# A change to a kernel

A Trainium2 kernel in raw Bass. Each change is traced through the code before it is run; then its result is given, and at the end why.

## The inputs

From the reference program:

~~~python
D_MODEL = 2048
BATCH = 1
SEQ = 256
DEPTH = 1
MIX_WIDTH = D_MODEL
GDN_WIDTH = MIX_WIDTH // 2
GDN_HEAD_DIM = 128
GDN_HEADS = GDN_WIDTH // GDN_HEAD_DIM
GDN_CHUNK = 64
CONV_WIDTH = 4
RG_WIDTH = MIX_WIDTH - GDN_WIDTH
RG_BLOCKS = 8
RG_BLOCK_DIM = RG_WIDTH // RG_BLOCKS
LRU_C = 8.0
N_GROUPS = 4
EXPERTS_PER_GROUP = 8
N_EXPERTS = N_GROUPS * EXPERTS_PER_GROUP
TOP_K = 2
EXPERT_FF = D_MODEL // 4
NORM_EPS = 1e-6
IN_COLS = 4 * GDN_WIDTH + 2 * GDN_HEADS + 2 * RG_WIDTH
kernel_name = "hymba_gdn_rglru_hmoe_block"
~~~

The reference program's inputs, by name, type and shape:

~~~text
x: float32 [1, 256, 2048]
norm_mix_w: float32 [1, 2048]
w_in: float32 [1, 2048, 6160]
gdn_conv_w: float32 [1, 4, 3072]
gdn_a_log: float32 [1, 8]
gdn_dt_bias: float32 [1, 8]
gdn_norm_w: float32 [1, 128]
rg_conv_w: float32 [1, 4, 1024]
rg_conv_b: float32 [1, 1024]
rg_w_rgate: float32 [1, 8, 128, 128]
rg_b_rgate: float32 [1, 1024]
rg_w_igate: float32 [1, 8, 128, 128]
rg_b_igate: float32 [1, 1024]
rg_lambda: float32 [1, 1024]
rg_norm_w: float32 [1, 1024]
w_out: float32 [1, 2048, 2048]
norm_ffn_w: float32 [1, 2048]
router_w_group: float32 [1, 2048, 4]
router_b_group: float32 [1, 4]
router_w_expert: float32 [1, 2048, 32]
router_b_expert: float32 [1, 32]
expert_w1: float32 [1, 32, 2048, 512]
expert_w3: float32 [1, 32, 2048, 512]
expert_w2: float32 [1, 32, 512, 2048]
norm_final_w: float32 [2048]
~~~

## The kernel

This version passes the check below. Parts that the changes do not touch are left out, as marked.

~~~python
from contextlib import ExitStack
import numpy as np
import concourse.bass as bass
from concourse import mybir
F32 = mybir.dt.float32
F32R = mybir.dt.float32r
I32 = mybir.dt.int32
BF16 = mybir.dt.bfloat16
U32 = mybir.dt.uint32
ALU = mybir.AluOpType
ACT = mybir.ActivationFunctionType
AX = mybir.AxisListType
P = 128
D = 2048
T = 256
NT = T // P
KD = D // P
NH = 8
HD = 128
TAPS = 4
GW = NH * HD
NG = 4
EG = 8
NE = NG * EG
FF = 512
FC = FF // P
SLOTS = 64
PIECE = 2048
RING = 3
COMB = (6, 7, 0, 1)
WOUT = [(n, c) for n in range(4) for c in (0, 2)] + [(n, c) for n in range(4) for c in (1, 3)]
LEVELS = 7
EPS = 1e-6
QSCALE = float(HD) ** -0.5
GELU_C = 0.044715
GELU_S = 0.7978845608028654
HD2 = D // 2
NP = NE // 2
QUAD = 4
NQUAD = NE // QUAD
C_ID = 0
C_BIG = C_ID + P
C_LV = C_BIG + P
C_TRI = C_LV + LEVELS * P
C_ONE = C_TRI + P
C_IO = C_ONE + P
C_GRP = C_IO + SLOTS
C_SEL = C_GRP + NE
C_END = C_SEL + 16
Q_CONV = 0
Q_RGC = 12
Q_CB = 16
Q_BR = 17
Q_BI = 18
Q_LAM = 19
Q_RGN = 20
Q_NG = 21
Q_OFF = 23
Q_BETA = 24
NQ = 26
def constants():
    c = np.zeros((P, C_END), np.float32)
    j, i = np.meshgrid(np.arange(P), np.arange(P), indexing="ij")
    c[:, C_ID:C_ID + P] = j == i
    c[:, C_BIG:C_BIG + P] = (j > i) * -1.0e30
    for l in range(LEVELS):
        b = 1 << l
        c[:, C_LV + l * P:C_LV + (l + 1) * P] = (j // (2 * b) == i // (2 * b)) & (j // b % 2 == 0) & (i // b % 2 == 1)
    c[:, C_TRI:C_TRI + P] = j < i
    c[:, C_ONE:C_ONE + P] = 1
    c[:, C_IO:C_IO + SLOTS] = np.arange(SLOTS)
    c[:, C_GRP:C_GRP + NE] = np.arange(NE) // EG
    c[:16, C_SEL:C_SEL + 16] = np.eye(16)
    return c
class Link:
    def __init__(self, eng, sem):
        self.eng, self.sem, self.base, self.n = eng, sem, 0, 0
    def __call__(self, ins):
        ins.then_inc(self.sem, 1)
        self.n += 1
        self.eng.wait_ge(self.sem, self.base + self.n)
        return ins
    def enter(self, turn, per):
        if not isinstance(self.base, int) or self.n:
            self.start = self.base + self.n
        else:
            self.start = self.base
        self.base, self.n, self.per = self.start + turn * per, 0, per
    def leave(self, turns):
        assert self.n == self.per, f"{self.sem} per body: {self.n}, not {self.per}"
        self.base, self.n = self.start + turns * self.per, 0
PER_DVE = 21
def build(nc, ins, out, slots=SLOTS):
    (x, norm_mix_w, w_in, gdn_conv_w, gdn_a_log, gdn_dt_bias, gdn_norm_w, rg_conv_w, rg_conv_b, rg_w_rgate,
     rg_b_rgate, rg_w_igate, rg_b_igate, rg_lambda, rg_norm_w, w_out, norm_ffn_w, router_w_group,
     router_b_group, router_w_expert, router_b_expert, expert_w1, expert_w3, expert_w2, norm_final_w, const) = ins
    with ExitStack() as ctx:
        def sb(name, shape, dt=F32):
            return ctx.enter_context(nc.sbuf_tensor(name, shape, dt))
        def sem(name):
            return ctx.enter_context(nc.semaphore(name))
        bank = [ctx.enter_context(nc.psum_tensor(f"bank{i}", [P, 512], F32)) for i in range(8)]
        with ExitStack() as rounded:
            def sbr(name, shape):
                return rounded.enter_context(nc.sbuf_tensor(name, shape, F32R))
            parts = sbr("act_parts", [P, 2, KD, T])
            wparts = sbr("w_parts", [P, RING, 2, PIECE])
            sbr("ew5_r", [P, 4096])
            fw_r = sbr("fw_r", [P, 6 * 2048])
            sbr("hT_r", [P, KD * T])
            sbr("mixT_r", [P, KD * T])
            cst_r = sbr("cst_r", [P, C_END])
            ye_r = sbr("ye_r", [P, 2, 1024])
            misc_r = sbr("misc_r", [P, 2688])
        ew = sb("ew", [P, 6, 4096])
        fw = sb("fw", [P, 6 * 2048])
        hT = sb("hT", [P, KD, T])
        mixT = sb("mixT", [P, KD, T])
        cst = sb("cst", [P, C_END])
        ye = sb("ye", [P, 2, 1024])
        misc = sb("misc", [P, 2688])
        class Region:
            def __init__(self, ap, size):
                self.ap, self.size, self.at = ap, size, 0
            def take(self, *dims):
                n = int(np.prod(dims))
                a = self.ap[:, self.at:self.at + n]
                self.at += n
                assert self.at <= self.size, (self.at, self.size)
                if len(dims) == 1:
                    return a
                names = "abcd"[:len(dims)]
                return a.rearrange(f"p ({' '.join(names)}) -> p {' '.join(names)}", **dict(zip(names, dims)))
        raw = fw[:, 0:RING * PIECE].rearrange("p (s n) -> p s n", s=RING)
        R1 = Region(ew[:, 5, :], 4096)
        R1b = Region(hT[:, :, :].rearrange("p a b -> p (a b)"), 4096)
        R2 = Region(ye[:, :, :].rearrange("p a b -> p (a b)"), 2048)
        R3 = Region(misc[:, :], 2688)
        cq = R1.take(3, T)
        th = R1.take(3, T)
        A = R1.take(2, 3, P)
        Dk = R1.take(3, P)
        vt = R1.take(NT, P)
        yv = R1.take(3, P)
        sq = R1.take(2, T)
        atm = R1b.take(LEVELS, NT, P)
        tt = R1b.take(2, NT, P)
        pm = R1b.take(NT, P)
        on = R1b.take(NT, P)
        dg = R1b.take(NT, P)
        sqy = R1b.take(T)
        yb = R1b.take(T)
        xc = R2.take(T)
        gg = R2.take(T)
        sz = R2.take(T)
        zr = R2.take(T)
        lru = R3.take(6, T)
        thz = R3.take(T)
        xr = R3.take(T)
        gl2 = R3.take(T)
        rgw = R3.take(2, P)
        prm = sb("prm", [P, NQ, NH])
        pc = sb("pc", [P, NQ])
        ph = sb("ph", [P, NQ])
        gnw = sb("gnw", [P, 1])
        mixw = sb("mixw", [P, KD])
        ffnw = sb("ffnw", [P, KD])
        sums = sb("sums", [P, NT, 4])
        k1 = sb("k1", [P, NT])
        wk = sb("wk", [P, NT])
        cqc = sb("cqc", [P, NT])
        ysum = sb("ysum", [P, NT])
        rk = sb("rk", [P, NT])
        sdk = sb("sdk", [P, NT])
        oss = sb("oss", [P, NT])
        fr = sb("fr", [P, 4])
        fi = sb("fi", [P, 4])
        rgp = sb("rgp", [P, 1])
        bigm = sb("bigm", [P, P], BF16)
        idb = sb("idb", [P, P], BF16)
        eps_c = sb("eps_c", [P, 2])
        stat = sb("stat", [P, 8])
        rows = sb("rows", [16, 3, P])
        rsel = sb("rsel", [16, 3, P])
        xn = mixT[:, :, :].rearrange("p (t k) i -> p t (k i)", t=NT)
        R0 = Region(fw[:, RING * PIECE:], 6144)
        junk = R0.take(D)
        wba = R0.take(KD, 16)
        vec = R0.take(2, P)
        bar = R0.take(12, T)
        tkn = R0.take(4, NT, 16)
        lamt = R0.take(6, NH)
        par16 = R0.take(4)
        cmask = R0.take(T)
        x2 = fw[:, 8192:12288].rearrange("p (t d) -> p t d", t=NT)
        hn_hi = [fw_r[:, D:2 * D], fw_r[:, 2 * D:3 * D]]
        hn_lo = [misc_r[:, 0:D], fw_r[:, 0:D]]
        wfin = fw[:, 0:D]
        rw = fw[:, 6144:6144 + KD * 36].rearrange("p (k n) -> p k n", k=KD)
        rb = fw[:, 6720:6756]
        R4 = Region(fw[:, 6756:8192], 1436)
        junk1 = R4.take(P)
        R4.at = 0
        lg = R4.take(NT, 8)
        le = R4.take(NT, NE)
        lm = R4.take(NT, NE)
        oh = R4.take(2, NT, NE)
        cnt = R4.take(4)
        m8 = R4.take(NT, 8)
        i8 = R4.take(NT, 8)
        gts = R4.take(NT, 8)
        slot = R4.take(NT, NE + 2)
        gate = R4.take(NT, NE)
        gcol = R4.take(NT, 2)
        i8u = sb("i8u", [P, NT, 8], U32)
        nrounds = sb("nrounds", [P, 1], I32)
        ffnp = sb("ffnp", [P, KD])
        gs = sb("gs", [P, QUAD])
        tri_one = sb("tri_one", [P, 2 * P], BF16)
        ohs = sb("ohs", [P, NT, NE], BF16)[:, :, :]
        gq = sb("gq", [P, NT, 2, 3])[:, :, :, :]
        R5 = Region(ew[:, 0, :], 4096)
        ewp = [ew[:, 5, :], mixT[:, :, :].rearrange("p a b -> p (a b)"), ew[:, 3, :], ew[:, 4, :], ew[:, 2, :],
               ew[:, 1, :]]
        y_hi = ye_r[:, :, :]
        hs = R5.take(FF)
        eth = R5.take(FC, SLOTS)
        gT = R5.take(FC, SLOTS)
        R5.take(NT, 2, 3 * SLOTS)
        R5r = Region(parts[:, 0].rearrange("p a b -> p (a b)"), 4096)
        R5r.at = R5.at - NT * 2 * 3 * SLOTS
        pickr = R5r.take(NT, 2, 3 * SLOTS)
        pick = pickr.bitcast(F32)
        placeT = R5r.take(2, 2, T)
        y_lo = [R5r.take(1024), cst_r[:, C_BIG:C_BIG + 1024]]
        xT = hT[:, :, :]
        junk2 = fw[:, D:2 * D]
        junk3 = fw[:, 7600:8112]
        ident = cst[:, C_ID:C_ID + P]
        ones = cst[:, C_ONE:C_ONE + P]
        FIRST = (0, 1, 4, 5, 6, 0, 1, 4)
        s_cst = sem("s_cst")
        s_x = sem("s_x")
        s_vec = sem("s_vec")
        s_wba = sem("s_wba")
        s_win = [sem(f"s_win{b}") for b in range(RING)]
        s_high = sem("s_high")
        s_restD = sem("s_restD")
        s_hH = sem("s_hH")
        s_hL = sem("s_hL")
        s_mixH = sem("s_mixH")
        s_mixL = sem("s_mixL")
        s_mixLP = sem("s_mixLP")
        s_x2e = sem("s_x2e")
        s_wfin = sem("s_wfin")
        s_rgw = sem("s_rgw")
        s_init = sem("s_init")
        s_vecT = sem("s_vecT")
        s_xss = sem("s_xss")
        s_xh = sem("s_xh")
        s_xT = sem("s_xT")
        s_hT = sem("s_hT")
        s_hTa = sem("s_hTa")
        s_ba = sem("s_ba")
        s_bath = sem("s_bath")
        s_barow = sem("s_barow")
        s_lex = sem("s_lex")
        s_par = sem("s_par")
        s_alog = sem("s_alog")
        s_tokT = sem("s_tokT")
        s_prm = sem("s_prm")
        s_proj = sem("s_proj")
        s_conv = sem("s_conv")
        s_th = sem("s_th")
        s_silu = sem("s_silu")
        s_evac = sem("s_evac")
        s_rx = sem("s_rx")
        s_gsq = sem("s_gsq")
        s_gv = sem("s_gv")
        s_gth = sem("s_gth")
        s_gate = sem("s_gate")
        s_sel = sem("s_sel")
        s_gb = sem("s_gb")
        s_rgmm = sem("s_rgmm")
        s_ri = sem("s_ri")
        s_la = sem("s_la")
        s_a = sem("s_a")
        s_m2 = sem("s_m2")
        s_mu = sem("s_mu")
        s_y = sem("s_y")
        s_kk = sem("s_kk")
        s_sq2 = sem("s_sq2")
        s_ssm = sem("s_ssm")
# ... lines 294 to 325 left out
        l_dve = sem("l_dve")
# ... lines 327 to 380 left out
        BLOCK_COL = [0, GW, 2 * GW, 3 * GW, 4 * GW + 2 * NH, 5 * GW + 2 * NH]
# ... lines 382 to 384 left out
        CAP = slots
        @block.sync
        def _(sp):
# ... lines 388 to 405 left out
            def slot_free(g):
                sp.wait_ge(s_restD, g - RING + 1)
            def load_block(h, b):
                sp.dma_start(raw[:, b % RING].rearrange("p (k n) -> p k n", k=KD),
                             w_in_v[:, :, bass.ds(h * P + BLOCK_COL[b], P)]).then_inc(s_win[b % RING], 16)
            def load_rg(h):
                sp.dma_start(rgw[:, 0, :], rg_w_rgate[0, h]).then_inc(s_rgw, 16)
                sp.dma_start(rgw[:, 1, :], rg_w_igate[0, h]).then_inc(s_rgw, 16)
# ... lines 414 to 436 left out
            def load_expert(e, piece):
                half, which = piece // 2, piece % 2
                if piece < 4:
                    src = (expert_w1, expert_w3)[which][0, e].rearrange("(p c k) n -> p c (k n)", p=P, c=2)[:, half]
                else:
                    src = expert_w2[0, e].rearrange("(p c k) n -> p c (k n)", p=P, c=2)[:, which]
                sp.dma_start(ewp[piece], src).then_inc(s_ew[piece], 16)
# ... lines 444 to 450 left out
            sp.wait_ge(s_nr, 1)
            rounds = sp.value_load(nrounds[0:1, 0:1], min_val=1, max_val=T // CAP)
            with sp.Fori(0, rounds) as r:
                with sp.Fori(1, NE) as e:
# ... lines 455 to 470 left out
        def _(pe):
            def mm(o, l, r, start, stop):
                return nc.tensor.matmul(o, l, r, start=start, stop=stop, skip_group_check=True)
            def tr(o, i, n=P):
                return nc.tensor.transpose(o, i, ident[0:n, 0:n])
# ... lines 476 to 495 left out
            def wait_piece(g):
                pe.wait_ge(s_restD, g + 1)
# ... lines 498 to 521 left out
            def values(h):
                pe.wait_ge(s_aq, h + 1)
                pe.wait_ge(s_silu, h * 3 + 3)
                for t in range(NT):
                    l = tr(bank[5][:, t * P:(t + 1) * P], cq[:, 2, t * P:(t + 1) * P])
                l.then_inc(s_vT, 1)
            def gates(h):
                pe.wait_ge(s_rgw, h * 32 + 32)
                pe.wait_ge(s_rx, h + 1)
                pe.wait_ge(s_D, h + 1)
                mm(bank[6][:, 0:T], rgw[:, 0, :], xc, True, True)
                mm(bank[6][:, T:], rgw[:, 1, :], xc, True, True).then_inc(s_rgmm, 1)
            def decay_rows(h):
                pe.wait_ge(s_sel, h + 1)
                mm(bank[6][:, 0:3 * P], cst[0:16, C_ONE:C_ONE + P], rsel[:, :, :].rearrange("p a b -> p (a b)"),
                   True, False)
                mm(bank[6][:, 0:P], idb[:, :], bigm[:, :], False, False)
                mm(bank[6][:, 2 * P:3 * P], idb[:, :], bigm[:, :], False, True).then_inc(s_gb, 1)
            def norms(h):
                pe.wait_ge(s_on, h + 1)
                for t in range(NT):
                    l = tr(bank[7][:, T + t * P:T + (t + 1) * P], on[:, t, :])
                l.then_inc(s_oT, 1)
                pe.wait_ge(s_dg, h + 1)
                mm(bank[6][:, 0:T], ones, dg.rearrange("p t i -> p (t i)"), True, True).then_inc(s_rb, 1)
# ... lines 547 to 591 left out
            def square_sums(h):
                pe.wait_ge(s_sqy, h + 1)
                for t in range(NT):
                    l = mm(bank[4][:, T + 4 + t:T + 5 + t], sqy[:, t * P:(t + 1) * P], ones[:, 0:1], True, True)
                l.then_inc(s_ssy, 1)
# ... lines 597 to 612 left out
                def fill(n):
                    for _ in range(n):
                        next(steps, None)
# ... lines 616 to 637 left out
            def early():
                pe.wait_ge(s_evac, NH * 6)
                for m in range(8):
                    if m < 2:
                        pe.wait_ge(s_mixL, m + 1)
                    elif m % 2 == 0:
                        pe.wait_ge(s_x2e, m // 2)
                    yield from wo(m, bank[0:2], m % 2 == 0, m % 2 == 1)
            steps = early()
            share = iter((0, 3, 3, 5, 5, 2, 3, 2, 3, 3, 3, 2, 3, 3, 3, 3, 2))
            def fill_w(n):
                for _ in range(next(share)):
                    next(steps)
# ... lines 651 to 657 left out
            def transposes(n):
                pe.wait_ge(s_x2, n + 1)
                for k in range(4):
                    for t in range(NT):
                        l = tr(bank[2 * n + k // 2][:, (k % 2 * NT + t) * P:(k % 2 * NT + t + 1) * P],
                               x2[:, t, (4 * n + k) * P:(4 * n + k + 1) * P])
                l.then_inc(s_h2mm, 1)
            def logits(n):
                if n == 0:
                    pe.wait_ge(s_rws, 1)
                pe.wait_ge(s_h2T, n + 1)
                for k in range(4 * n, 4 * n + 4):
                    for t in range(NT):
                        l = mm(bank[t][:, 0:NG + NE], hT[:, k, t * P:(t + 1) * P], rw[:, k, :],
                               k == 0, k == KD - 1)
                return l
# ... lines 674 to 702 left out
            def transposes_last(t):
                pe.wait_ge(s_x3, t + 1)
                for k in range(4):
                    l = tr(bank[6 + t][:, k * P:(k + 1) * P], x2[:, t, (12 + k) * P:(13 + k) * P])
                l.then_inc(s_h2l, 1)
            def logits_last(t):
                pe.wait_ge(s_h2T, 4 + t)
                for k in range(12, 16):
                    l = mm(bank[t][:, 0:NG + NE], hT[:, k, t * P:(t + 1) * P], rw[:, k, :], False, k == KD - 1)
                l.then_inc(s_lgt, 1)
# ... lines 713 to 734 left out
            pe.wait_ge(s_nr, 1)
            rounds = pe.value_load(nrounds[0:1, 0:1], min_val=1, max_val=T // CAP)
            def gather_group(o, g):
                for c in range(2):
                    for lo in range(2):
                        for t in range(NT):
                            k = 2 * g + c
                            l = mm(o[:, c * T:(c + 1) * T], (hn_lo if lo else hn_hi)[t][:, k * P:(k + 1) * P],
                                   pickr[:, t, :, 0:P], lo == 0 and t == 0, lo == 1 and t == NT - 1)
                l.then_inc(s_xg, 1)
            def gate_slots():
                for pair in range(2):
                    at = pair * 4
                    for to, rows, cols in ((slice(at, at + 4, 3), slice(0, P), slice(0, 3, 2)),
                                           (slice(at + 1, at + 3), slice(SLOTS, SLOTS + P), slice(0, 2))):
                        for t in range(NT):
                            l = mm(bank[7][:, to], pick[:, t, pair, rows], gq[:, t, pair, cols], t == 0, t == NT - 1)
                l.then_inc(s_gsm, 1)
            def gather_first(n, r):
                pe.wait_ge(s_pick, n + 1)
                pe.wait_ge(s_turn, r + 1)
                for g in range(5):
                    gather_group(bank[FIRST[g]], g)
            def gather_second(n):
                for g in range(5, 8):
                    if g == 6:
                        pe.wait_ge(s_xeA, n * 4 + 1)
                    else:
                        pe.wait_ge(s_xeD, n * 4 + (1 if g == 5 else 2))
                    gather_group(bank[FIRST[g]], g)
                pe.wait_ge(s_gq0, 1)
                gate_slots()
# ... lines 767 to 789 left out
            def places(n, first):
                if not first:
                    for t in range(NT):
                        pe.wait_ge(s_add[t], n * 8)
                for pair in range(2):
                    for v in range(2):
                        for t in range(NT):
                            l = tr(bank[6 + pair][:, (v * NT + t) * P:(v * NT + t + 1) * P],
                                   pick[:, t, pair, v * SLOTS:v * SLOTS + P])
                l.then_inc(s_placeT_mm, 1)
            def quad(n, q, first, last):
                for j in range(QUAD):
                    e = pe.snap(n * QUAD + j)
                    for half in range(2):
# ... lines 804 to 810 left out
                        for k in range(KD // 2):
                            for which in range(2):
                                l = mm(bank[2][which * 64:which * 64 + 64, :],
                                       xT[:, half * 8 + k, j * SLOTS:(j + 1) * SLOTS],
                                       ewp[half * 2 + which].rearrange("p (k n) -> p k n", n=FF)[:, k, :],
                                       half == 0 and k == 0, half == 1 and k == KD // 2 - 1)
# ... lines 817 to 855 left out
        def _(act):
# ... lines 857 to 873 left out
            def high(g, slot, use, halves=(0, 1)):
                act.wait_ge(s_win[slot], use * 16)
                if not (isinstance(g, int) and g < RING):
                    act.wait_ge(s_proj, g - RING + 1)
                for i in halves:
                    cols = slice(i * PIECE // 2, (i + 1) * PIECE // 2)
                    act.activation(wparts[:, slot, 0, cols], raw[:, slot, cols], ACT.Copy).then_inc(s_high, 1)
# ... lines 881 to 890 left out
            def evac(h, b):
                act.wait_ge(s_proj, h * 6 + b + 1)
                src = bank[b % 2][:, 0:T]
                if b == 3:
                    act.activation(thz, src, ACT.Tanh, scale=0.5)
                act.activation((th[:, 0], th[:, 1], th[:, 2], zr, xr, gg)[b], src, ACT.Copy).then_inc(s_evac, 1)
            def tanh_half(h, b):
                act.wait_ge(s_conv, h * 3 + b + 1)
                act.activation(th[:, b], cq[:, b], ACT.Tanh, scale=0.5).then_inc(s_th, 1)
            def squares(h):
                act.wait_ge(s_silu, h * 3 + 2)
                act.activation(sq.rearrange("p b i -> p (b i)"), cq[:, 0:2, :].rearrange("p b i -> p (b i)"),
                               ACT.Square).then_inc(s_sq2, 1)
            def decays(h):
                act.wait_ge(s_gb, h + 1)
                for q, bias in ((0, Q_NG), (1, Q_OFF), (2, Q_NG + 1)):
                    l = act.activation(Dk[:, q], bank[6][:, q * P:(q + 1) * P], ACT.Exp, bias=pc[:, bias:bias + 1])
                l.then_inc(s_D, 1)
            def out_squares(h):
                act.wait_ge(s_o, h + 1)
                for t in range(NT):
                    l = act.activation(junk1, bank[7][:, t * P:(t + 1) * P], ACT.Square, accum_out=oss[:, t:t + 1])
                    link(l)
            def roots(h):
                act.wait_ge(s_w, h + 1)
                for t in range(NT):
                    act.activation(fr[:, t:t + 1], oss[:, t:t + 1], ACT.Sqrt, scale=1.0 / HD, bias=cqc[:, t:t + 1])
                act.wait_ge(s_k1, h + 2)
                act.activation(fr[:, 2:4], ysum[:, :], ACT.Sqrt).then_inc(s_rt, 1)
            def scaled(h):
                act.wait_ge(s_f, h + 1)
                for t in range(NT):
                    l = act.activation(on[:, t, :], bank[7][:, t * P:(t + 1) * P], ACT.Copy, scale=fi[:, t:t + 1])
                l.then_inc(s_on, 1)
                for t in range(NT):
                    l = act.activation(dg[:, t, :], ident, ACT.Copy, scale=fi[:, 2 + t:3 + t])
                l.then_inc(s_dg, 1)
            def values(h):
                act.wait_ge(s_vT, h + 1)
                act.wait_ge(s_sdk, h + 1)
                for t in range(NT):
                    l = act.activation(vt[:, t, :], bank[5][:, t * P:(t + 1) * P], ACT.Copy, scale=sdk[:, t:t + 1])
                l.then_inc(s_vt, 1)
            def gates(h):
                act.wait_ge(s_rgmm, h + 1)
                act.wait_ge(s_ph, h + 1)
                act.activation(lru[:, 0], bank[6][:, 0:T], ACT.Tanh, scale=0.5, bias=ph_bias(0)).then_inc(s_ri, 1)
                act.activation(lru[:, 1], bank[6][:, T:], ACT.Tanh, scale=0.5, bias=ph_bias(1)).then_inc(s_ri, 1)
            def gelu_square(h):
                act.wait_ge(s_evac, h * 6 + 6)
                act.activation(gl2, gg, ACT.Square, scale=GELU_C ** 0.5).then_inc(s_gsq, 1)
            def factors(h):
                act.wait_ge(s_la, h + 1)
                act.activation(lru[:, 3], lru[:, 2], ACT.Exp)
                act.activation(lru[:, 4], lru[:, 2], ACT.Exp, scale=2.0)
                act.activation(lru[:, 5], lru[:, 2], ACT.Tanh).then_inc(s_a, 1)
                act.wait_ge(s_gv, h + 1)
                act.activation(gl2, gl2, ACT.Tanh, scale=GELU_S).then_inc(s_gth, 1)
            def key_norms(h):
                act.wait_ge(s_k1, h + 1)
                act.activation(sdk[:, :], k1[:, :], ACT.Sqrt).then_inc(s_sdk, 1)
                act.wait_ge(s_m2, h + 1)
                act.activation(lru[:, 4], lru[:, 5], ACT.Sqrt, scale=-1.0).then_inc(s_mu, 1)
            def y_square(h):
                act.wait_ge(s_y, h + 1)
                act.activation(sqy, yb, ACT.Square, scale=0.5).then_inc(s_sqy, 1)
# ... lines 957 to 968 left out
            def ph_bias(i):
                return ph[:, Q_BR + i:Q_BR + i + 1]
# ... lines 971 to 981 left out
            PER = 2
# ... lines 983 to 1029 left out
            def high_out(m):
                high(NH * 6 + m, m % RING, NH * 2 + m // RING + 1)
            def mix_high():
                act.wait_ge(s_proj, NH * 6)
                act.wait_ge(s_mix, 8)
                for lo, hi in ((0, 4), (8, 12)):
                    act.activation(parts[:, 0, lo:hi, :], mixT[:, lo:hi, :], ACT.Copy).then_inc(s_mixH, 1)
            def mix_high_late():
                act.wait_ge(s_mix, 2 * NH - 2)
                for lo, hi in ((4, 7), (12, 15)):
                    act.activation(parts[:, 0, lo:hi, :], mixT[:, lo:hi, :], ACT.Copy).then_inc(s_mixH, 1)
# ... lines 1041 to 1073 left out
            def high_rows(t, lo, hi):
                act.activation(hn_hi[t].rearrange("q (k p) -> q k p", k=KD)[:, :, lo:hi],
                               x2[:, t].rearrange("q (p k) -> q k p", k=KD)[:, :, lo:hi], ACT.Copy).then_inc(s_hnH, 1)
            def row_squares(n, t):
                act.activation(junk3, x2[:, t, n * 512:(n + 1) * 512], ACT.Square,
                               accum_out=sums[:, t, n:n + 1]).then_inc(s_sums, 1)
                act.wait_ge(s_sums, n * NT + t + 1)
# ... lines 1081 to 1114 left out
            act.wait_ge(s_nr, 1)
            rounds = act.value_load(nrounds[0:1, 0:1], min_val=1, max_val=T // CAP)
            act.wait_ge(s_ffnp, 16)
            def gate_slots(n):
                act.wait_ge(s_gsm, n + 1)
                for side in range(2):
                    rows = slice(side * 64, side * 64 + SLOTS)
                    l = act.activation(gs[rows, :].rearrange("p (a b) -> p a b", b=2),
                                       bank[7][rows, 0:8].rearrange("p (a b) -> p a b", b=4)[:, :, 2 * side:2 * side + 2],
                                       ACT.Copy)
                l.then_inc(s_gs, 1)
            def gathered(n, banks):
                for g in (1, 3, 5, 7):
                    act.wait_ge(s_xg, n * 8 + g + 1)
                    for c in range(2):
                        l = act.activation(xT[:, 2 * g + c, :], bank[banks[g]][:, c * T:(c + 1) * T], ACT.Copy,
                                           scale=ffnp[:, 2 * g + c:2 * g + c + 1])
                    l.then_inc(s_xeA, 1)
            def quad(n, last):
                for j in range(QUAD):
# ... lines 1135 to 1139 left out
                    act.wait_ge(s_HT, e + 1)
                    act.activation(eth, bank[3][:, :].rearrange("p (k i) -> p k i", k=FC)[:, :, 0:SLOTS],
                                   ACT.Tanh, scale=0.5).then_inc(s_eth, 1)
                    if j == 1:
# ... lines 1144 to 1170 left out
        def _(dve):
            link = Link(dve, l_dve)
            V = nc.vector
# ... lines 1174 to 1212 left out
            def rest(g, slot):
                dve.wait_ge(s_high, g * 2 + 2)
                V.tensor_tensor(wparts[:, slot, 1, :], raw[:, slot, :], wparts[:, slot, 0, :],
                                ALU.subtract).then_inc(s_restD, 1)
            for g in range(RING):
                rest(g, g)
            B = [bar[0:16, i] for i in range(12)]
# ... lines 1220 to 1253 left out
            def params(h):
                if isinstance(h, int) and h == 0:
                    link(V.tensor_copy(pc[:, 0:Q_BR], prm[:, 0:Q_BR, 0]))
                else:
                    link(V.tensor_copy(pc[:, :], prm[:, :, h]))
            def conv(h, b):
                dve.wait_ge(s_evac, h * 6 + b + 1)
                conv_taps(h, cq[:, b], th[:, b], b, s_conv)
            def silu(h, b):
                dve.wait_ge(s_th, h * 3 + b + 1)
                V.scalar_tensor_tensor(cq[:, b], th[:, b], 1.0, cq[:, b], ALU.add, ALU.mult).then_inc(s_silu, 1)
            def conv_rx(h):
                dve.wait_ge(s_evac, h * 6 + 5)
                conv_taps(h, xc, xr, "rx", s_rx)
            def silu_z(h):
                V.scalar_tensor_tensor(sz, thz, 1.0, zr, ALU.add, ALU.mult)
            def select(h):
                if not (isinstance(h, int) and h == 0):
                    dve.wait_ge(s_gb, h)
                V.tensor_scalar(rsel[:, :, :], rows[:, :, :], cst[0:16, bass.ds(h + (C_SEL + NH), 1)], None, ALU.mult).then_inc(s_sel, 1)
            def head_params(h):
                V.tensor_copy(ph[:, :], prm[:, :, h]).then_inc(s_ph, 1)
                dve.wait_ge(s_ph, h + 1)
            def gates(h):
                dve.wait_ge(s_gsq, h + 1)
                V.scalar_tensor_tensor(gl2, gl2, 1.0, gg, ALU.add, ALU.mult).then_inc(s_gv, 1)
                dve.wait_ge(s_ri, h * 2 + 2)
                V.tensor_scalar(lru[:, 2], lru[:, 0], 1.0, ph[:, Q_LAM:Q_LAM + 1], ALU.add, ALU.mult).then_inc(s_la, 1)
            def factors(h):
                dve.wait_ge(s_gth, h + 1)
                link(V.scalar_tensor_tensor(gg, gl2, 1.0, gg, ALU.add, ALU.mult))
                dve.wait_ge(s_a, h + 1)
                V.scalar_tensor_tensor(lru[:, 5], lru[:, 4], 1.0, lru[:, 5], ALU.add, ALU.mult).then_inc(s_m2, 1)
            def weights(h):
                dve.wait_ge(s_k1, h + 1)
                link(V.reciprocal(rk[:, :], k1[:, :]))
                link(V.tensor_tensor(wk[:, :], rk[:, :], ph[:, Q_BETA:Q_BETA + NT], ALU.mult))
            def norm_sums(h, last):
                dve.wait_ge(s_ssm, h + 1)
                if last:
                    V.tensor_scalar(ysum[:, :], bank[4][:, T + 4:T + 6], 1.0 / HD, EPS, ALU.mult, ALU.add)
                V.tensor_scalar(k1[:, :], bank[4][:, T:T + NT], 4 * EPS, None, ALU.add).then_inc(s_k1, 1)
            def invert(h):
                dve.wait_ge(s_rt, h + 1)
                V.reciprocal(fi[:, :], fr[:, :]).then_inc(s_f, 1)
            def finish(h, rgn):
                dve.wait_ge(s_oT, h + 1)
                V.scalar_tensor_tensor(mixT[:, h, :], bank[7][:, T:], gnw[:, 0:1], sz, ALU.mult, ALU.mult)\
                    .then_inc(s_mix, 1)
                dve.wait_ge(s_rb, h + 1)
                V.scalar_tensor_tensor(mixT[:, h + NH, :], yb, rgn, bank[6][:, 0:T], ALU.mult, ALU.mult)\
                    .then_inc(s_mix, 1)
                dve.wait_ge(s_mix, h * 2 + 2)
            def system(h):
                weights(h)
                dve.wait_ge(s_kk, h + 1)
                dve.wait_ge(s_D, h + 1)
                V.scalar_tensor_tensor(A[:, 1, 0:2, :], bank[5][:, T:].rearrange("p (t i) -> p t i", t=NT), wk[:, 0:1],
                                       Dk[:, 0:2, :], ALU.mult, ALU.mult)
                V.scalar_tensor_tensor(A[:, :, 2, :], bank[4][:, 0:T].rearrange("p (b i) -> p b i", b=2), wk[:, 1:2],
                                       Dk[:, 2:3, :].broadcast_to([P, 2, P]), ALU.mult, ALU.mult).then_inc(s_aa, 1)
                dve.wait_ge(s_aa, h + 1)
                m0 = cst[:, C_LV:C_LV + P].rearrange("p (a i) -> p a i", a=1).broadcast_to([P, NT, P])
                idb_ = ident.rearrange("p (a i) -> p a i", a=1).broadcast_to([P, NT, P])
                link(V.tensor_tensor(atm[:, 0], A[:, 1, 0:3:2, :], m0, ALU.mult))
                V.tensor_tensor(tt[:, 1], idb_, atm[:, 0], ALU.subtract).then_inc(s_X, 1)
                dve.wait_ge(s_X, h * (LEVELS - 1) + 1)
                V.transpose(tt[:, 0].rearrange("p t i -> p (t i)"), tt[:, 1].rearrange("p t i -> p (t i)"))\
                    .then_inc(s_T, 1)
                V.scalar_tensor_tensor(A[:, 0, 0:2, :], bank[5][:, 0:T].rearrange("p (t i) -> p t i", t=NT), wk[:, 0:1],
                                       Dk[:, 0:2, :], ALU.mult, ALU.mult).then_inc(s_aq, 1)
                dve.wait_ge(s_aq, h + 1)
            def query_norms(h):
                V.tensor_scalar(cqc[:, :], bank[4][:, T + NT:T + 2 * NT], 4.0 * HD * EPS, 16.0 * HD * EPS * EPS,
                                ALU.mult, ALU.add).then_inc(s_w, 1)
                dve.wait_ge(s_w, h + 1)
            def heads(h, between):
                LU = LEVELS - 1
                between(0)
                for lv in range(1, LEVELS):
                    dve.wait_ge(s_U, h * LU + lv)
                    u = bank[2][:, :].rearrange("p (b t i) -> p b t i", b=2, t=NT)
                    if lv < LU - 1:
                        V.tensor_tensor(tt[:, 0], tt[:, 0], u[:, 0], ALU.subtract).then_inc(s_T, 1)
                        dve.wait_ge(s_T, h * LU + lv + 1)
                        V.transpose(tt[:, 1].rearrange("p t i -> p (t i)"), tt[:, 0].rearrange("p t i -> p (t i)"))\
                            .then_inc(s_X, 1)
                    elif lv == LU - 1:
                        V.tensor_tensor(tt, tt, u, ALU.subtract).then_inc(s_T, 1)
                    else:
                        dve.wait_ge(s_T, h * LU + LU)
                        V.tensor_tensor(tt[:, 1], tt[:, 1], u[:, 1], ALU.subtract).then_inc(s_X, 1)
                    between(lv)
                dve.wait_ge(s_vt, h + 1)
                dve.wait_ge(s_r1m, h + 1)
                V.tensor_tensor(yv[:, 1, :], vt[:, 1, :], bank[5][:, P:2 * P], ALU.subtract).then_inc(s_r1, 1)
                between(LEVELS)
            def recur(h):
                link(V.scalar_tensor_tensor(lru[:, 1], lru[:, 1], 1.0, xc, ALU.add, ALU.mult))
                dve.wait_ge(s_mu, h + 1)
                link(V.scalar_tensor_tensor(lru[:, 2], lru[:, 1], 0.5, lru[:, 4], ALU.mult, ALU.mult))
                link(V.tensor_tensor_scan(lru[:, 0], lru[:, 3], lru[:, 2], 0.0, ALU.mult, ALU.add))
                V.tensor_tensor(yb, lru[:, 0], gg, ALU.mult).then_inc(s_y, 1)
            params(0)
            for b in range(3):
                conv(0, b)
                if b:
                    rest(b + 3, b)
                silu(0, b)
            dve.wait_ge(s_lex, 2)
            log1p(lamt[:, 3], lamt[:, 1], lamt[:, 4], lamt[:, 5], lamt[:, 0])
            link(V.tensor_tensor(lamt[:, 4], lamt[:, 2], lamt[:, 3], ALU.add))
            V.tensor_scalar(prm[:, Q_LAM, :], lamt[:, 4], -0.5 * 8.0, None, ALU.mult)
            rest(6, 0)
            conv_rx(0)
            rest(7, 1)
            silu_z(0)
            dve.wait_ge(s_tokT, 1)
            link(V.tensor_copy(tkn, bank[7][:, 0:P].rearrange("p (q t i) -> p q t i", q=4, t=NT)))
            V.tensor_scalar(prm[:, Q_NG:Q_NG + NT, :], tkn[:, 0, :, NH:], -1.0, None, ALU.mult)
            V.tensor_copy(prm[:, Q_OFF, :], tkn[:, 2, 0, NH:])
            V.tensor_copy(prm[:, Q_BETA:Q_BETA + NT, :], tkn[:, 1, :, 0:NH]).then_inc(s_prm, 1)
            dve.wait_ge(s_prm, 1)
            link(V.tensor_copy(pc[:, Q_NG:], prm[:, Q_NG:, 0]))
            select(0)
            norm_sums(0, False)
            head_params(0)
            system(0)
            def body(i, first):
                h = i - 1
                def between(n):
                    if n == 0:
                        gates(h)
                    elif n == 1:
                        factors(h)
                        rest(h * 6 + 8, 2)
                    elif n == 2:
                        params(i)
                        if not first:
                            invert(h - 1)
                        query_norms(h)
                        conv(i, 0)
                    elif n == 3:
                        rest(i * 6 + 3, 0)
                    elif n == 4:
                        if not first:
                            finish(h - 1, rgp[:, 0:1])
                            silu_z(h)
                        select(i)
                        silu(i, 0)
                    elif n == 5:
                        rest(i * 6 + 4, 1)
                        conv(i, 1)
                    elif n == 6:
                        recur(h)
                        silu(i, 1)
                    elif n == 7:
                        rest(i * 6 + 5, 2)
                        conv(i, 2)
                heads(h, between)
                rest(i * 6 + 6, 0)
                silu(i, 2)
                conv_rx(i)
                link(V.tensor_copy(rgp[:, :], ph[:, Q_RGN:Q_RGN + 1]))
                norm_sums(i, True)
                head_params(i)
                system(i)
                rest(i * 6 + 7, 1)
            body(1, True)
            with dve.Fori(2, NH) as i:
                link.enter(i - 2, PER_DVE)
                body(i, False)
                link.leave(NH - 2)
            def rest_out(m):
                rest(NH * 6 + m, m % RING)
            def mix_rest(n, view):
                dve.wait_ge(s_mixH, n)
                V.tensor_tensor(view(parts[:, 1]), view(mixT[:, :, :]), view(parts[:, 0]), ALU.subtract)\
                    .then_inc(s_mixL, 1)
            def add_out(n, o, step):
                for t in range(NT):
                    l = V.tensor_tensor(x2[:, t, n * 512:(n + 1) * 512], x2[:, t, n * 512:(n + 1) * 512],
                                        o[t][:, :], ALU.add)
                l.then_inc(step, 1)
            def add_early(n):
                dve.wait_ge(s_proj, NH * 6 + 2 * n + 2)
                add_out(n, bank[0:2], s_x2e)
            def between(n):
                h = NH - 1
                if n == 0:
                    gates(h)
                    mix_rest(1, lambda a: a[:, 0:4, :])
                    mix_rest(2, lambda a: a[:, 8:12, :])
                elif n == 1:
                    factors(h)
                    rest_out(2)
                elif n == 2:
                    invert(h - 1)
                    query_norms(h)
                    add_early(0)
                elif n == 3:
                    rest_out(3)
                elif n == 4:
                    finish(h - 1, rgp[:, 0:1])
                    silu_z(h)
                    rest_out(4)
                elif n == 5:
                    recur(h)
                    add_early(1)
                elif n == 6:
                    rest_out(5)
                elif n == 7:
                    rest_out(6)
                    add_early(2)
            dve.wait_ge(s_x2r, 16)
            heads(NH - 1, between)
            dve.wait_ge(s_ssy, NH)
            V.tensor_scalar(ysum[:, :], bank[4][:, T + 4:T + 6], 1.0 / HD, EPS, ALU.mult, ALU.add).then_inc(s_k1, 1)
            rest_out(7)
            invert(NH - 1)
            rest_out(8)
            add_early(3)
            rest_out(9)
            finish(NH - 1, ph[:, Q_RGN:Q_RGN + 1])
            mix_rest(5, lambda a: a.rearrange("p (a b) t -> p a b t", b=NH)[:, :, NH - 1, :])
            dve.wait_ge(s_x2e, 4)
            for m in range(10, 12):
                rest_out(m)
            dve.wait_ge(s_rw, 16 * 4)
            V.tensor_tensor(rw, rw, ffnw[:, :].rearrange("p (k a) -> p k a", a=1).broadcast_to([P, KD, NG + NE]),
                            ALU.mult).then_inc(s_rws, 1)
            def low_rows(t, lo, hi):
                V.tensor_tensor(hn_lo[t].rearrange("q (k p) -> q k p", k=KD)[:, :, lo:hi],
                                x2[:, t].rearrange("q (p k) -> q k p", k=KD)[:, :, lo:hi],
                                hn_hi[t].rearrange("q (k p) -> q k p", k=KD)[:, :, lo:hi], ALU.subtract)\
                    .then_inc(s_hnL, 1)
            V.memset(lg, -3.0e38)
            V.memset(slot[:, :, NE:], -1.0)
            for n in range(3):
                dve.wait_ge(s_proj, NH * 6 + 8 + 2 * n + 2)
                add_out(n, bank[2 * n:2 * n + 2], s_x2)
                for m in range(12 + 2 * n, min(14 + 2 * n, 16)):
                    rest_out(m)
            if CAP < SLOTS:
                link(V.memset(pickr, 0.0))
            for t in range(NT):
                dve.wait_ge(s_hnH, t + 1)
                low_rows(t, 0, 96)
            def add_last(t):
                if t == 0:
                    dve.wait_ge(s_wl, 1)
                else:
                    dve.wait_ge(s_proj, NH * 6 + 16)
                V.tensor_tensor(x2[:, t, 1536:], x2[:, t, 1536:], bank[6 + t][:, :], ALU.add).then_inc(s_x3, 1)
            def row_sum(t):
                dve.wait_ge(s_sums, 3 * NT + t + 1)
                V.tensor_reduce(stat[:, t:t + 1], sums[:, t, :], AX.X, ALU.add).then_inc(s_sumd, 1)
            def row_rstd(t):
                dve.wait_ge(s_hss, t + 1)
                V.reciprocal(stat[:, 4 + t:5 + t], stat[:, 2 + t:3 + t]).then_inc(s_rstd, 1)
                dve.wait_ge(s_rstd, t + 1)
            def route(t):
                dve.wait_ge(s_lgt, t + 1)
                lgp = bank[t][:, 0:NG + NE]
                V.scalar_tensor_tensor(le[:, t], lgp[:, NG:], stat[:, 4 + t:5 + t], rb[:, NG:], ALU.mult, ALU.add)
                link(V.scalar_tensor_tensor(lg[:, t, 0:NG], lgp[:, 0:NG], stat[:, 4 + t:5 + t], rb[:, 0:NG],
                                            ALU.mult, ALU.add))
                if t == 0:
                    row_sum(1)
                link(V.max(m8[:, t], lg[:, t]))
                V.tensor_scalar(gts[:, t, 0:1], m8[:, t, 0:1], -1.0, None, ALU.mult)
                link(V.max_index(i8u[:, t], m8[:, t], lg[:, t]))
                link(V.tensor_copy(i8[:, t], i8u[:, t]))
                link(V.tensor_scalar(lm[:, t], cst[:, C_GRP:C_GRP + NE], i8[:, t, 0:1], -1.0e30,
                                     ALU.not_equal, ALU.mult))
                if t == 0:
                    row_rstd(1)
                link(V.tensor_tensor(lm[:, t], lm[:, t], le[:, t], ALU.add))
                link(V.max(m8[:, t], lm[:, t]))
                link(V.max_index(i8u[:, t], m8[:, t], lm[:, t]))
                link(V.tensor_copy(i8[:, t], i8u[:, t]))
                for k in range(2):
                    l = V.tensor_scalar(oh[:, k, t], cst[:, C_IO:C_IO + NE], i8[:, t, k:k + 1], None, ALU.is_equal)
                link(l)
            add_last(0)
            row_sum(0)
            row_rstd(0)
            dve.wait_ge(s_hnH, 3)
            low_rows(0, 96, P)
            add_last(1)
            route(0)
            route(1)
            V.tensor_tensor(ohs, oh[:, 0], oh[:, 1], ALU.add).then_inc(s_oh, 1)
            V.tensor_tensor(gts[:, :, 2:3], m8[:, :, 1:2], m8[:, :, 0:1], ALU.subtract).then_inc(s_gex, 1)
            dve.wait_ge(s_hnH, 4)
            low_rows(1, 96, P)
            dve.wait_ge(s_rank, 1)
            link(V.scalar_tensor_tensor(slot[:, :, 0:NE], bank[5][:, 0:NT * NE].rearrange("p (t e) -> p t e", t=NT), 1.0,
                                        ohs, ALU.add, ALU.mult))
            link(V.tensor_scalar(slot[:, :, 0:NE], slot[:, :, 0:NE], -1.0, None, ALU.add))
            iota = cst[:, C_IO:C_IO + CAP].rearrange("p (a s) -> p a s", a=1)
            def picks(q):
                for t in range(NT):
                    for j in range(QUAD):
                        blocks = pickr[:, t, j // 2].rearrange("p (b s) -> p b s", b=3)
                        s = slot[:, t, bass.ds(q * QUAD + j, 1)]
                        if j % 2 == 0:
                            l = V.tensor_scalar(blocks[:, 0:3:2, 0:CAP], iota.broadcast_to([P, 2, CAP]), s, None,
                                                ALU.is_equal)
                        else:
                            l = V.tensor_scalar(blocks[:, 1:2, 0:CAP], iota, s, None, ALU.is_equal)
                l.then_inc(s_pick, 1)
            def gates_of(q):
                return V.tensor_copy(gq[:, :, :, 1:3],
                                     gate[:, :, bass.ds(q * QUAD, QUAD)].rearrange("p t (a b) -> p t a b", b=2))
            picks(0)
            link(V.tensor_reduce(cnt[:, 0:1], bank[5][:, 2 * NE:3 * NE], AX.X, ALU.max))
            link(V.tensor_scalar(cnt[:, 1:2], cnt[:, 0:1], float(CAP), 1.0, ALU.is_gt, ALU.add))
            for q in range(2, T // CAP):
                link(V.scalar_tensor_tensor(cnt[:, 1:2], cnt[:, 0:1], float(q * CAP), cnt[:, 1:2],
                                            ALU.is_gt, ALU.add))
            V.tensor_copy(nrounds[:, :], cnt[:, 1:2]).then_inc(s_nr, 1)
            dve.wait_ge(s_route, 1)
            link(V.tensor_scalar(gts[:, :, 4:5], gts[:, :, 3:4], 1.0, None, ALU.add))
            link(V.tensor_tensor(gts[:, :, 5:6], gts[:, :, 4:5], gts[:, :, 1:2], ALU.mult))
            link(V.reciprocal(gcol[:, :, 0:1], gts[:, :, 5:6]))
            link(V.tensor_tensor(gcol[:, :, 0:1], gcol[:, :, 0:1], stat[:, 4:6].rearrange("p (t a) -> p t a", a=1),
                                 ALU.mult))
            link(V.tensor_tensor(gcol[:, :, 1:2], gcol[:, :, 0:1], gts[:, :, 3:4], ALU.mult))
            for t in range(NT):
                V.tensor_scalar(gate[:, t], oh[:, 0, t], gcol[:, t, 0:1], None, ALU.mult)
                l = V.tensor_copy(gq[:, t, :, 0:1], stat[:, 4 + t:5 + t].rearrange("p (a b) -> p a b", b=1)
                                  .broadcast_to([P, 2, 1]))
            link(l)
            for t in range(NT):
                l = V.scalar_tensor_tensor(gate[:, t], oh[:, 1, t], gcol[:, t, 1:2], gate[:, t], ALU.mult, ALU.add)
            link(l)
            gates_of(0).then_inc(s_gq0, 1)
            V.memset(cnt[:, 2:3], 0.0).then_inc(s_turn, 1)
            dve.wait_ge(s_nr, 1)
            rounds = dve.value_load(nrounds[0:1, 0:1], min_val=1, max_val=T // CAP)
            def gathered(n, banks):
                for g in (0, 2, 4, 6):
                    dve.wait_ge(s_xg, n * 8 + g + 1)
                    for c in range(2):
                        l = V.tensor_scalar(xT[:, 2 * g + c, :], bank[banks[g]][:, c * T:(c + 1) * T],
                                            ffnp[:, 2 * g + c:2 * g + c + 1], None, ALU.mult)
                    l.then_inc(s_xeD, 1)
            def adds(n, pair):
                m = dve.snap(n * 2 + pair)
                for i in range(8):
                    t, col = i // 4, i % 4
                    x2c = x2[:, t, col * 512:(col + 1) * 512]
                    dve.wait_ge(s_comb, m * 8 + i + 1)
                    V.tensor_tensor(x2c, x2c, bank[COMB[i % 4]][:, :], ALU.add).then_inc(s_add[t], 1)
            def quad(n, q, first, last):
                b3 = bank[3][:, :].rearrange("p (k i) -> p k i", k=FC)
                for j in range(QUAD):
                    e = dve.snap(n * QUAD + j)
                    dve.wait_ge(s_eth, e + 1)
                    V.scalar_tensor_tensor(eth, eth, 1.0, b3[:, :, 0:SLOTS], ALU.add, ALU.mult).then_inc(s_u, 1)
                    dve.wait_ge(s_u, e + 1)
                    V.scalar_tensor_tensor(gT, eth, 0.5, b3[:, :, SLOTS:], ALU.mult, ALU.mult).then_inc(s_g, 1)
                    if j == 0 and not first:
                        adds(dve.snap(n - 1), 1)
                    if j == 1:
                        dve.wait_ge(s_placeT_mm, n + 1)
                        if last:
                            link(V.tensor_scalar(slot, slot, -float(CAP), None, ALU.add))
                        gates_of(0 if last else q + 1)
                        picks(0 if last else q + 1)
                    if j == 2:
                        adds(n, 0)
                    if j == 3 and not last:
                        gathered(dve.snap(n + 1), (0, 1) * 4)
                    for side in range(2):
                        for i in range(2):
                            half = side ^ (j % 2)
                            rows, cols = slice(side * 64, side * 64 + 64), slice(i * 512, (i + 1) * 512)
                            dve.wait_ge(s_yeA, e * 4 + side * 2 + i + 1)
                            l = V.tensor_tensor(y_lo[half][rows, cols], bank[4 + i][rows, :], y_hi[rows, half, cols],
                                                ALU.subtract)
                    l.then_inc(s_yeD, 1)
            dve.wait_ge(s_ffnp, 16)
            with dve.Fori(0, rounds) as r:
                link.enter(r, 1)
                gathered(dve.snap(r * NQUAD), FIRST)
                quad(dve.snap(r * NQUAD), 0, True, False)
                with dve.Fori(1, NQUAD - 1) as q:
                    quad(dve.snap(r * NQUAD + q), q, False, False)
                quad(dve.snap(r * NQUAD + (NQUAD - 1)), NQUAD - 1, False, True)
                adds(dve.snap(r * NQUAD + (NQUAD - 1)), 1)
                V.memset(cnt[:, 2:3], 0.0).then_inc(s_turn, 1)
                link.leave(rounds)
            dve.wait_ge(s_wfin, 16)
            for t in range(NT):
                dve.wait_ge(s_frt, t + 1)
                link(V.reciprocal(stat[:, 4 + t:5 + t], stat[:, 2 + t:3 + t]))
                for i in range(2):
                    c = slice(i * 1024, (i + 1) * 1024)
                    V.scalar_tensor_tensor(x2[:, t, c], x2[:, t, c], stat[:, 4 + t:5 + t], wfin[:, c],
                                           ALU.mult, ALU.mult).then_inc(s_fin, 1)
        @block.gpsimd
        def _(pool):
            G = nc.gpsimd
            def heads(h):
                pool.wait_ge(s_aa, h + 1)
                for lv in range(1, LEVELS):
                    m = cst[:, C_LV + lv * P:C_LV + (lv + 1) * P].rearrange("p (a i) -> p a i", a=1)
                    G.tensor_tensor(atm[:, lv], A[:, 1, 0:3:2, :], m.broadcast_to([P, NT, P]), ALU.mult).then_inc(s_atm, 1)
            pool.wait_ge(s_cst, 16)
            G.tensor_copy(bigm[:, :], cst[:, C_BIG:C_BIG + P])
            G.tensor_copy(idb[:, :], ident).then_inc(s_mask, 1)
            G.tensor_copy(tri_one[:, :], cst[:, C_TRI:C_TRI + 2 * P]).then_inc(s_tri, 1)
            with pool.Fori(0, NH) as i:
                heads(i)
            for n, lo, hi in ((3, 4, 7), (4, 12, 15)):
                pool.wait_ge(s_mixH, n)
                G.tensor_tensor(parts[:, 1, lo:hi, :], mixT[:, lo:hi, :], parts[:, 0, lo:hi, :], ALU.subtract)\
                    .then_inc(s_mixLP, 1)
_INS = ["x", "norm_mix_w", "w_in", "gdn_conv_w", "gdn_a_log", "gdn_dt_bias", "gdn_norm_w", "rg_conv_w", "rg_conv_b",
        "rg_w_rgate", "rg_b_rgate", "rg_w_igate", "rg_b_igate", "rg_lambda", "rg_norm_w", "w_out", "norm_ffn_w",
        "router_w_group", "router_b_group", "router_w_expert", "router_b_expert", "expert_w1", "expert_w3",
        "expert_w2", "norm_final_w"]
def kernel(**inputs):
    import numpy as _np
    import concourse.bacc as _bacc
    from concourse import mybir as _mybir
    from concourse.bass_utils import run_bass_kernel_spmd as _run
    nc = _bacc.Bacc("TRN2", target_bir_lowering=False, num_devices=1)
    arrays, args = {}, []
    for name in _INS:
        a = _np.ascontiguousarray(inputs[name])
        arrays[f"in_{name}_dram"] = a
        args.append(nc.dram_tensor(f"in_{name}_dram", a.shape, _mybir.dt.from_np(a.dtype), kind="ExternalInput").ap())
    arrays["shape_constants"] = constants()
    args.append(nc.dram_tensor("shape_constants", (P, C_END), F32, kind="ExternalInput").ap())
    res = nc.dram_tensor("out_0_dram", (1, T, D), F32, kind="ExternalOutput").ap()
    build(nc, args, res)
    r = _run(nc, [arrays], core_ids=[0])
    return r.results[0]["out_0_dram"]
~~~

## The check

Each version is built for the chip and then run in the instruction-level simulator with its race detector on. The run must end, and the outputs must be finite and agree with the reference within bounds. A version can fail by a data race, a semaphore race, a deadlock, NaN or inf, wrong values, a read of memory that it has not written, or a refusal by the build. The simulator fills memory that was never written with NaN and refuses most reads of bytes that still belong to an earlier tile.

## Change 1, to the kernel above

~~~diff
--- before.py
+++ after.py
@@ -90,7 +90,7 @@
         assert self.n == self.per, f"{self.sem} per body: {self.n}, not {self.per}"
         self.base, self.n = self.start + turns * self.per, 0
 PER_DVE = 21
-def build(nc, ins, out, slots=SLOTS):
+def build(nc, ins, out, slots=16):
     (x, norm_mix_w, w_in, gdn_conv_w, gdn_a_log, gdn_dt_bias, gdn_norm_w, rg_conv_w, rg_conv_b, rg_w_rgate,
      rg_b_rgate, rg_w_igate, rg_b_igate, rg_lambda, rg_norm_w, w_out, norm_ffn_w, router_w_group,
      router_b_group, router_w_expert, router_b_expert, expert_w1, expert_w3, expert_w2, norm_final_w, const) = ins
@@ -1494,8 +1494,6 @@
                 add_out(n, bank[2 * n:2 * n + 2], s_x2)
                 for m in range(12 + 2 * n, min(14 + 2 * n, 16)):
                     rest_out(m)
-            if CAP < SLOTS:
-                link(V.memset(pickr, 0.0))
             for t in range(NT):
                 dve.wait_ge(s_hnH, t + 1)
                 low_rows(t, 0, 96)
@@ -1566,6 +1564,8 @@
             def gates_of(q):
                 return V.tensor_copy(gq[:, :, :, 1:3],
                                      gate[:, :, bass.ds(q * QUAD, QUAD)].rearrange("p t (a b) -> p t a b", b=2))
+            if CAP < SLOTS:
+                link(V.memset(pick, 0.0))
             picks(0)
             link(V.tensor_reduce(cnt[:, 0:1], bank[5][:, 2 * NE:3 * NE], AX.X, ALU.max))
             link(V.tensor_scalar(cnt[:, 1:2], cnt[:, 0:1], float(CAP), 1.0, ALU.is_gt, ALU.add))
~~~

### Trace

1. The hunks.
 - Hunk 1: the default `slots` goes from 64 to 16, so `CAP = slots` is 16. It reaches `iota`, the picks' columns, the round count and the slot shift.
 - Hunk 2: removes `link(V.memset(pickr, 0.0))`, after the third `add_out` and before `low_rows`.
 - Hunk 3: adds `link(V.memset(pick, 0.0))` just before `picks(0)`. The bytes are the same, but the operand is the F32 bitcast. It uses `l_dve`.

2. Shapes at CAP=16. `T // CAP` is 16, so `nrounds` lies in 1..16. 256 tokens with two experts each give 512 assignments over 32 experts, a mean of 16. One round is enough only if every expert gets exactly 16. For count 17, `is_gt 16` gives 1, plus 1, so 2 rounds. For count 33 the q=2 term adds one, so 3. For count 256 the last threshold is 240, giving 16, which equals `max_val`. The counts close.

3. Are the columns beyond CAP defined? Each (t, pair) has three 64-column blocks. `blocks[:, 0:3:2, 0:CAP]` writes columns 0..15 and 128..143, and `blocks[:, 1:2, 0:CAP]` writes 64..79. `gather_group` reads 0..127, and `gate_slots` and `places` read 64..191 too. Columns 16..63 and their like come only from the memset. It covers all 768 columns, and later picks touch only the first 16 of a block, so the zeros persist. No NaN arises here.

4. Can the memset overwrite data still being read? R5 has taken 512+256+256 = 1024 columns, so `pickr` is columns 1024..1791 of `parts[:, 0]`, which is k = 4..6. `WOUT[14]` is (3, 1), taken as chunk k=4..7. The old place had waited only for `s_proj` at NH*6+14, which covers m=0..13, so m=14 could still be reading. The new place follows `add_last(1)`, whose `dve.wait_ge(s_proj, NH * 6 + 16)` covers m=14 and 15. The move closes that hazard.

5. Memset against `picks(0)` on DVE. The Trainium skill (VectorE: DVE Perf Modes) says the drain between Vector operations is not a data-visibility fence. `link` waits on the memset's own completion before the first pick, which orders these writes. In-loop picks(q) wait `s_placeT_mm >= n+1`, after the previous readers.

6. Does the extra link break `leave`? At this point `link.leave(NH - 2)` has restored an integer base. The memset adds one to `n`, and `enter` takes `base + n` as its start. Each round has one link, `slot - CAP` in the last quad, and `link.enter(r, 1)` expects 1. The count agrees.

7. A second round. The last quad subtracts 16 from `slot`, so slots 16..31 become 0..15, and `picks(0)` rebuilds. Slots of -1 become -17 and match nothing. `s_turn` rises once before the loop and once per round, against `s_turn >= r + 1`. Expert counters use r*NQUAD+q, and the adds to x2 accumulate. `iota` starts at column 1408 of `cst`, while `y_lo[1]` covers 128..1151, so the iota survives. `gather_next`, `combine` and `quad` are partly left out; the printed lines show no fault.

8. Operand types. The gather is `mm(..., hn_hi[t]..., pickr[:, t, :, 0:P], ...)`, a float32r matmul. Who writes its moving operand, under which dtype? `picks` writes through `pickr`, float32r. The removed memset did too. The new one writes `pick = pickr.bitcast(F32)`, so one producer of a float32r matmul operand now declares plain float32.

9. Does the code elsewhere treat this as allowed? `parts`, `wparts`, `hn_hi` and `hn_lo` are written by ACT copies or DVE/Pool subtractions into float32r tensors. `fw_r`, `cst_r` and `ye_r` are separate allocations over the same addresses as the F32 ones, opened and released first. A bitcast would have been shorter. That layout fits a builder that requires producers of float32r operands to round to that type, tracked per tensor. The bitcast stays inside `act_parts`, so the new F32 write is in the same tensor the matmul reads. Zero has the same bits in both types, so numerically nothing is lost; only a dtype check could object. The Trainium skill does not say whether such a check exists or exempts a memset.

10. Reads of float32r bytes as F32, in `gate_slots` and `places`, go the other way and are untouched. The F32 memset in SBUF on VectorE is otherwise an ordinary operand, and space does not change.

11. Weighing. Ordering, coverage, link counts and round arithmetic close. The riskiest access is the F32 memset feeding a float32r matmul. If the builder checks rounding, refusal comes before any run and on every schedule. Multi-round behaviour in unprinted lines is a lesser risk. The forecast leans to a refusal by the build, with real uncertainty, since the rule is inferred from the code's layout.

Verdict before the run: the build refuses it (chance of passing: 42 in 100).

### Result

The version passed the check.

## Why change 1 passed

A near version failed with a data race:

~~~text
RaceCondition: Single-core race (core 0)
WRITE(act_parts) without proper synchronization with prior op READ(act_parts) which is PE instruction #3130, but this WRITE is only synchronized with PE instructions through #3120.
Prior Instruction I-2005 :  PE Matmult out=[dt.float32@bank6_set:[[512, 128], [1, 512]]] in=[dt.float32r@w_parts_set+10240:[[12288, 128], [1, 512]], dt.float32r@act_parts_set+1024:[[8192, 128], [1, 128]]] start_tensor_calc=False stop_tensor_calc=False tile_size=(128, 128) tile_position=(0, 0) 
Current Instruction I-5047 : DVE Memset out=[dt.float32@act_parts_set+1024:[[8192, 128], [1, 768]]] mode=Const constant=0  update:S[l_dve]++1
~~~

From that version to this one:

~~~diff
--- before.py
+++ after.py
@@ -1495,6 +1495,4 @@
                 for m in range(12 + 2 * n, min(14 + 2 * n, 16)):
                     rest_out(m)
-            if CAP < SLOTS:
-                link(V.memset(pick, 0.0))
             for t in range(NT):
                 dve.wait_ge(s_hnH, t + 1)
@@ -1567,4 +1565,6 @@
                 return V.tensor_copy(gq[:, :, :, 1:3],
                                      gate[:, :, bass.ds(q * QUAD, QUAD)].rearrange("p t (a b) -> p t a b", b=2))
+            if CAP < SLOTS:
+                link(V.memset(pick, 0.0))
             picks(0)
             link(V.tensor_reduce(cnt[:, 0:1], bank[5][:, 2 * NE:3 * NE], AX.X, ALU.max))
~~~

`pickr` takes 768 columns from column 1024 of `parts[:, 0]`, that is k = 4, 5, 6. The output projection reads those columns as `act_parts`, and `WOUT[14]` is (3, 1), the chunk that starts at k = 4. The memset must come after the PE has finished that read.

The near version put it straight after the third `add_out`. The last `s_proj` wait before it is `dve.wait_ge(s_proj, NH * 6 + 8 + 2 * n + 2)` with n = 2, which is NH*6+14 and covers m = 0 to 13. The message names the uncovered pair: I-2005, a matmul into bank 6 reading `act_parts_set+1024`, against I-5047, the DVE Memset at the same offset. Its weights at `w_parts_set+10240` are the low half of ring slot 2, which fits m = 14 (14 % 3 = 2).

At the new place DVE has already run `add_last(1)`, whose `dve.wait_ge(s_proj, NH * 6 + 16)` covers m = 14 and 15. `link` then holds `picks(0)` until the memset has completed, and the memset still supplies the zeros outside columns 0 to 15 of each block. The ordering rule comes from the code's waits and the race message. The pass shows that the build accepts the F32 memset through `pick`; it proves nothing about the chip.

The trace in hindsight. Step 8 read the dtypes correctly. Step 9 drew an inference from them, and step 11 turned that inference, applied to a memset, into the forecast. The separate `sbr` allocations were read as a sign of a builder rule that every producer of a float32r operand must write float32r, and the rule was then applied to `V.memset(pick, 0.0)`. Step 9 itself said that the Trainium skill does not state how a memset is treated.

What the printed code did show is `pick = pickr.bitcast(F32)`: a view inside a tensor that is itself allocated as F32R, holding a constant 0.0 that no rounding changes. A refusal was possible, while every fault that could be traced had closed. The near version's message shows the same `dt.float32@act_parts_set+1024` Memset built and run, so the build did not refuse it; the exact check remains unseen.

Steps 2 to 7 recount correctly: 1 to 16 rounds, 768 columns, k = 4 to 6, one link per round, and iota at column 1408 clear of 128 to 1151. Step 4 had found the real risk and its closing line.

To carry over. When a memset of a reused region moves, compute the highest reader count its preceding waits cover and match that to the last matmul that reads those columns. Do not let a builder rule inferred only from the layout of allocations settle the forecast for a memset, when nothing shown states how a memset is treated.
